# A change to a kernel

A Trainium2 kernel in raw Bass. Each change is traced through the code before it is run; then its result is given, and at the end why.

## The inputs

From the reference program:

~~~python
D_MODEL = 1024
BATCH = 1
SEQ = 512
DEPTH = 2
CHUNK = 64
N_MIXERS = 2
N_A_LAYERS = (DEPTH + 1) // 2
N_B_LAYERS = DEPTH // 2
SGU_CHUNK = 2 * CHUNK
SGU_HALF = D_MODEL
SGU_GROUPS = 16
SGU_GROUP_DIM = SGU_HALF // SGU_GROUPS
RWKV_HEAD_DIM = 64
RWKV_HEADS = D_MODEL // RWKV_HEAD_DIM
DECAY_LORA = 64
AAA_LORA = 64
GATE_LORA = 160
GN_EPS = 64e-5
N_SHIFT_MIX = 6
FFN_DIM = 2816
CONV_WIDTH = 3
RMS_EPS = 1e-6
DEPTH_2 = 1
GRID_W = 64
WIN_H_MAX = 8
WIN_W = 16
ATTN_HEADS = 8
ATTN_HEAD_DIM = 64
ATTN_WIDTH = ATTN_HEADS * ATTN_HEAD_DIM
DN_HEADS = 4
DN_HEAD_DIM = 128
DN_WIDTH = DN_HEADS * DN_HEAD_DIM
DN_CONV = 5
DN_CHUNK = 64
D_MIX = ATTN_WIDTH + DN_WIDTH
IN_COLS = 3 * ATTN_WIDTH + 4 * DN_WIDTH + 4 * DN_HEADS
N_GROUPS = 8
EXPERTS_PER_GROUP = 8
N_EXPERTS = N_GROUPS * EXPERTS_PER_GROUP
TOP_K_IN_GROUP = 2
D_EXPERT = D_MODEL // 4
MOE_BLOCK = 256
EPS = 1e-6
_drawn_inputs = setup_inputs
def setup_inputs(seed=0):
    out = dict(first_inputs(seed))
    for name, value in second_inputs(seed + 1).items():
        if name != "x":
            out[name + "_2"] = value
    return out
def setup_inputs(seed=0):
    import zlib
    import numpy as np
    out = dict(_drawn_inputs(seed))
    spreads = {}
    factors = {'sgu_g_v': 3.198,
     'rwkv_w1': 8.0,
     'rwkv_w2': 8.0,
     'rwkv_a1': 8.0,
     'rwkv_a2': 8.0,
     'rwkv_ln_b': 2.775,
     'ln1_g_2': 3.812,
     'attn_q_norm_g_2': 7.062,
     'attn_k_norm_g_2': 7.128,
     'attn_out_norm_g_2': 15.359,
     'dn_out_norm_g_2': 7.665,
     'ln2_g_2': 4.716,
     'router_group_b_2': 22.301,
     'router_expert_b_2': 16.935}
    for name, (base, spread) in spreads.items():
        noise = np.random.default_rng([zlib.crc32(name.encode()), seed]).standard_normal(out[name].shape)
        drawn = base * np.exp(spread * noise) if base else spread * noise
        out[name] = __import__('jax').numpy.asarray(drawn.astype(out[name].dtype))
    for name, factor in factors.items():
        out[name] = (out[name] * factor).astype(out[name].dtype)
    return out
~~~

## The kernel

This version passes the check below. Parts that the changes do not touch are left out, as marked.

~~~python
from contextlib import ExitStack
import numpy as np
import concourse.bass as bass
from concourse import mybir
F32 = mybir.dt.float32
F32R = mybir.dt.float32r
I32 = mybir.dt.int32
BF16 = mybir.dt.bfloat16
ALU = mybir.AluOpType
ACT = mybir.ActivationFunctionType
AX = mybir.AxisListType
MUL, ADD, SUB, MAX, MIN = ALU.mult, ALU.add, ALU.subtract, ALU.max, ALU.min
S = 512
D = 1024
KT = 8
# ... lines 16 to 80 left out
class Signal:
# ... lines 82 to 92 left out
    def mark(self, *key):
        return self.count(1, key)
    def landing(self, *key):
        return self.count(16, key)
    def also(self, *key):
        self.at[key] = self.n
# ... lines 99 to 102 left out
class Board:
# ... lines 104 to 106 left out
    def sem(self, name, engine):
        s = Signal(self, engine, self.ctx.enter_context(self.nc.semaphore(name)))
        self.signals.append(s)
# ... lines 110 to 132 left out
    def then_inc(self, sem, by):
        return self
# ... lines 135 to 140 left out
    def wait_ge(self, sem, value):
        if self.real and self.met.get(sem.num, 0) < value:
            self.met[sem.num] = value
            self.real.wait_ge(sem, value)
# ... lines 145 to 172 left out
def weaving(steps, width):
    steps, now = list(steps), []
    while steps or now:
        while steps and len(now) < width:
            now.append(steps.pop(0))
        for g in list(now):
            try:
                next(g)
# ... lines 181 to 183 left out
def weave(steps, width):
    for _ in weaving(steps, width):
        pass
def lay_in_turn(generators):
    left = list(generators)
    while left:
        for g in list(left):
            try:
                next(g)
# ... lines 193 to 197 left out
class Kit:
# ... lines 199 to 202 left out
        self.ps = ctx.enter_context(nc.psum_tensor("ps", [128, 8, 512], F32))
# ... lines 204 to 216 left out
    def lay(self, offset, *tensors):
        got = []
        for name, shape, *dt in tensors:
            t, offset = self.place(name, shape, dt[0] if dt else F32, offset)
            got.append(t)
        return *got, offset
    def dram(self, name, shape):
        return self.nc.dram_tensor(name, shape, F32, kind="Internal").ap()
# ... lines 225 to 232 left out
    def memory(self):
# ... lines 234 to 238 left out
        *ring, xs0 = self.lay(ring0, *((f"raw{i}", [128, 2048]) for i in range(2)),
                              *((f"w{x}{i}", [128, 2048], F32R) for x in "hl" for i in range(2)))
        self.RAW, self.WH, self.WL = ring[0:2], ring[2:4], ring[4:6]
        cut0 = xs0 - 32768
        self.XH, self.XL, base = self.lay(xs0, ("xh", [128, KT, S], F32R), ("xl", [128, KT, S], F32R))
# ... lines 244 to 249 left out
        self.AR, self.KB, self.LW, self.OMM, self.PC, q0 = self.lay(
            base, ("AR", [128, 2, KT, S]), ("KB", [128, KT, S]), ("LW", [128, KT, S]), ("OMM", [128, 48]), ("PC", [128, KT, 8]))
# ... lines 252 to 261 left out
        for i, at in enumerate((dict(TT=q0, RKB=q0 + 4096, AKV=q0 + 12288), dict(TT=cut0, RKB=cut0 + 4096, AKV=cut0 + 12288),
                                dict(TT=cut0 + 16384, RKB=ring0 + 8192, AKV=cut0 + 20480))):
            self.sets.append({x: self.lay(at[x], (f"q{x}{i}", shapes[x]))[0] for x in shapes})
# ... lines 265 to 301 left out
        for i in range(2):
            lg, pm, pt, x = self.lay(x, (f"LG{i}", [128, S]), (f"PM{i}", [128, S]), (f"PT{i}", [128, S]))
            self.LG.append(lg[:, :])
            self.PM.append(pm[:, :])
            self.PT.append(pt[:, :])
# ... lines 307 to 324 left out
        for s in range(2):
            a, o, x = self.lay(ring0 - 12288 + 4096 * s, (f"row{s}", [128, 4, 64]), (f"blk{s}", [128, 4, 2 * NP]))
            self.row.append(a)
            self.blk_of.append(o)
# ... lines 329 to 338 left out
    def weights(self):
        A = self.A
        items, self.first = [], {}
        def feed(name, n, kind="split", begin="split"):
            self.first[name] = len(items)
            for i in range(A[name].shape[0]):
                items.append((A[name][i], n, begin if i == 0 else kind))
        feed("sgu_u", 2048)
        feed("sgu_v", 2048)
        feed("sgu_o", 2048)
        feed("up0", 2048)
        feed("down0", 1408)
        feed("lora1", 1024)
        feed("rwkv_kr", 2048)
        feed("lora2a", 2048, begin="raw")
        feed("rwkv_v", 2048)
        feed("lora2b", 2048, begin="raw")
        feed("rwkv_o", 2048, begin="late")
        feed("up1", 2048)
        feed("down1", 1408)
        feed("in2_qk", 2048)
        feed("in2_v", 2048)
        feed("in2_ab", 1024)
        feed("in2_dn", 2048)
# ... lines 363 to 369 stand in the diff
        for i, (_, _, _, _, s) in enumerate(self.items):
            if s is not None:
                self.before[i] = held.get(s)
                held[s] = i
    def uses(self):
        self.u, at = {}, 0
        for name, n in (("n_mix0", 1), ("sgu_u", 8), *((f"sgu_v{i}", 4) for i in range(4)), ("sgu_mix", 8), ("sgu_o", 8),
                        ("n_ffn0", 1), ("up0", 44), ("down0", 8), ("n_mix1", 1), ("turn0", 1), ("turn1", 1), ("turn2", 2),
                        ("turn3", 8), ("turn4", 4), ("kk", 8), ("turn44", 4), ("lora_wa", 16), ("turn5", 2), ("rk0", 2),
                        ("turn52", 2), ("rk2", 2), ("turn54", 2), ("rk4", 2), ("turn56", 2), ("rk6", 2)):
            self.u[name] = at
# ... lines 381 to 387 stand in the diff
            at += n
        at = 0
        for name, n in (("dn_vk", 8), ("dn_q", 8), ("dn_inv", 20), ("dn_uv", 8), ("dn_w", 8)):
            self.u2[name] = 2000 + at
            at += n
        at = 0
        for name, n in (("sq_oo", 4), ("out2", 8), ("n_ln2", 1), ("route", 1), ("tok", 16), ("rank", 1), ("place", 1)):
            self.u2[name] = 3000 + at
            at += n
        self.u |= self.u2
    def signals(self):
        s = self.board.sem
        self.x_in = [s(f"x_in{i}", "DMA") for i in range(4)]
        self.const_in, self.sgu_in = s("const_in", "DMA"), s("sgu_in", "DMA")
        self.raw_in = [s(f"raw_in{i}", "DMA") for i in range(2)]
        self.h_out, self.h_in, self.r8_in, self.v_out = (s(x, "DMA") for x in ("h_out", "h_in", "r8_in", "v_out"))
        self.bias_in = [s(f"bias_in{i}", "DMA") for i in range(4)]
        self.v_in = [s(f"v_in{i}", "DMA") for i in range(4)]
        self.diag_out, self.inv_out = s("diag_out", "DMA"), s("inv_out", "DMA")
        self.diag_in = {x: s(f"diag_in_{x}", "DMA") for x in ("rw", "dn0", "dn1")}
        self.inv_in = {x: s(f"inv_in_{x}", "DMA") for x in ("rw", "dn0", "dn1")}
        for q in range(4):
# ... lines 410 to 418 left out
        (self.gemm_sum, self.norm_sum, self.mix_sum, self.scale_sum, self.solve_sum, self.recur_sum, self.group_sum, self.score_sum,
         self.turn_sum, self.value_sum, self.inside_sum, self.delta_sum, self.expert_sum) = (
            s(x, "PE") for x in ("gemm_sum", "norm_sum", "mix_sum", "scale_sum", "solve_sum", "recur_sum", "group_sum", "score_sum",
                                 "turn_sum", "value_sum", "inside_sum", "delta_sum", "expert_sum"))
        (self.w_high, self.x_high, self.square, self.rstd, self.act_out, self.act_mix, self.act_scale, self.act_solve, self.act_recur,
         self.act_group, self.act_attn, self.act_delta, self.act_expert) = (
            s(x, "ACT") for x in ("w_high", "x_high", "square", "rstd", "act_out", "act_mix", "act_scale", "act_solve", "act_recur",
                                  "act_group", "act_attn", "act_delta", "act_expert"))
        (self.w_low, self.x_low, self.sumsq, self.normed, self.dve_out, self.conv, self.dve_mix, self.dve_scale, self.dve_solve,
         self.dve_diag, self.dve_recur, self.dve_group, self.dve_attn, self.dve_delta, self.dve_route, self.dve_expert) = (
            s(x, "DVE") for x in ("w_low", "x_low", "sumsq", "normed", "dve_out", "conv", "dve_mix", "dve_scale", "dve_solve",
                                  "dve_diag", "dve_recur", "dve_group", "dve_attn", "dve_delta", "dve_route", "dve_expert"))
        (self.pool_sgu, self.pool_scale, self.pool_solve, self.pool_delta, self.pool_expert) = (
            s(x, "POOL") for x in ("pool_sgu", "pool_scale", "pool_solve", "pool_delta", "pool_expert"))
def load_weights(K, e, begin, end):
    for i in range(begin, end):
        src, n, _, r, _ = K.items[i]
        if i >= 2:
            if K.items[i - 2][2] == "raw":
                e.wait_ge(*K.gemm_sum("item", i - 2))
            else:
                e.wait_ge(*K.w_low(i - 2))
        e.dma_start(K.RAW[r][:, 0:n], src).then_inc(*K.raw_in[r].landing(i))
def weight_high(K, e, i):
    _, n, _, r, s = K.items[i]
    e.wait_ge(*K.raw_in[r](i))
    if K.before[i] is not None:
        e.wait_ge(*K.gemm_sum("item", K.before[i]))
    e.activation(K.WH[s][:, 0:n], K.RAW[r][:, 0:n], ACT.Copy).then_inc(*K.w_high.mark(i))
def weight_low(K, e, i):
    _, n, _, r, s = K.items[i]
    e.wait_ge(*K.w_high(i))
    e.tensor_tensor(K.WL[s][:, 0:n], K.RAW[r][:, 0:n], K.WH[s][:, 0:n].bitcast(F32), SUB).then_inc(*K.w_low.mark(i))
def next_high(K, e, i):
    if i + 1 < len(K.items) and K.items[i + 1][2] == "split":
        weight_high(K, e, i + 1)
def next_low(K, e, i):
    if i + 1 < len(K.items) and K.items[i + 1][2] == "split":
        weight_low(K, e, i + 1)
def gemm_pe(K, e, name, stage, nm, x_high, x_low, mt=2, at=0, ready=None, begin=0):
    use = K.u[stage if begin == 0 else f"{stage}{begin}"] - begin
    for i in range(begin // mt, (begin + nm) // mt):
        item = K.first[name] + at + i
        s = K.items[item][4]
        h = K.WH[s][:, 0:mt * 1024].rearrange("p (m k j) -> p m k j", m=mt, j=128)
        l = K.WL[s][:, 0:mt * 1024].rearrange("p (m k j) -> p m k j", m=mt, j=128)
        e.wait_ge(*K.w_low(item))
        for k in range(KT):
            if i == 0:
                e.wait_ge(*K.x_low(ready or stage, k))
            for q in range(mt):
                u = use + mt * i + q
                o = K.ps[:, u % 8]
                if k == 0:
                    for t in K.board.emptied(u - 8):
                        e.wait_ge(*t)
                e.matmul(o, h[:, q, k], x_high[:, k], start=k == 0, stop=False)
                e.matmul(o, h[:, q, k], x_low[:, k], start=False, stop=False)
                last = e.matmul(o, l[:, q, k], x_high[:, k], start=False, stop=k == KT - 1)
                if k == KT - 1:
                    last.then_inc(*K.gemm_sum.mark(stage, mt * i + q))
        K.gemm_sum.also("item", item)
def gemm_tok_pe(K, e, name, stage, chunks, cols, ready):
    for ch in chunks:
        item = K.first[name] + ch
        s = K.items[item][4]
        h = K.WH[s][:, 0:KT * cols].rearrange("p (k j) -> p k j", k=KT)
        l = K.WL[s][:, 0:KT * cols].rearrange("p (k j) -> p k j", k=KT)
        e.wait_ge(*K.w_low(item))
        e.wait_ge(*K.x_low(ready, KT - 1))
        for n in range(4):
# ... lines 490 to 493 left out
            for k in range(KT):
                xh, xl = K.XH[:, k, 128 * n:128 * n + 128], K.XL[:, k, 128 * n:128 * n + 128]
# ... lines 496 to 498 left out
            last.then_inc(*K.gemm_sum.mark(stage, ch, n))
        K.gemm_sum.also("item", item)
# ... lines 501 to 529 left out
def x_high_act(K, e, stage, k, x, token, high, free=()):
    e.wait_ge(*token)
    for t in free:
        e.wait_ge(*t)
    e.activation(high[:, k], x, ACT.Copy).then_inc(*K.x_high.mark(stage, k))
def x_low_dve(K, e, stage, k, x, high, low):
    e.wait_ge(*K.x_high(stage, k))
    e.tensor_tensor(low[:, k], x, high[:, k].bitcast(F32), SUB).then_inc(*K.x_low.mark(stage, k))
def norm_act(K, e, stage, split_as, free=()):
    rstd_act(K, e, stage)
    for k in range(KT):
        x_high_act(K, e, split_as, k, K.T[1 + k % 3], K.normed(stage, k), K.XH, free)
def norm_dve(K, e, stage, gain, gk, split_as):
    def scaled(k):
        if k > 2:
            e.wait_ge(*K.x_low(split_as, k - 3))
# ... lines 546 to 548 left out
    for k in range(KT):
        if k + 1 < KT:
            scaled(k + 1)
        x_low_dve(K, e, split_as, k, K.T[1 + k % 3], K.XH, K.XL)
def norm_in_place_dve(K, e, stage, gain, gk, free=()):
# ... lines 554 to 560 left out
def residual_dve(K, e, stage, norm, m):
    u = K.u[stage] + m
    e.wait_ge(*K.gemm_sum(stage, m))
# ... lines 564 to 573 left out
def last_square_act(K, e, m):
    e.wait_ge(*K.dve_out("down1", m))
# ... lines 576 to 578 left out
def last_residual_dve(K, e, m):
    u = K.u["down1"] + m
    e.wait_ge(*K.gemm_sum("down1", m))
    e.tensor_tensor(K.H[:, m], K.ps[:, u % 8], K.H[:, m], ADD).then_inc(*K.dve_out.mark("down1", m))
    K.board.empty(u, K.dve_out("down1", m))
# ... lines 584 to 608 left out
def last_norms_act(K, e):
    e.wait_ge(*K.normed("eps"))
    rows_rstd_act(K, e, "n_ln1", K.T[5], K.EE[:, 0:1])
    for k in range(KT):
        x_high_act(K, e, "in2_qk", k, K.T[1 + k % 3], K.normed("n_ln1", k), K.XH)
    rows_rstd_act(K, e, "n_fin", K.T[4], K.prm("eps"))
def last_norms_dve(K, e):
    def scaled(k):
        if k > 2:
            e.wait_ge(*K.x_low("in2_qk", k - 3))
# ... lines 619 to 623 left out
    for k in range(KT):
        if k + 1 < KT:
            scaled(k + 1)
        x_low_dve(K, e, "in2_qk", k, K.T[1 + k % 3], K.XH, K.XL)
# ... lines 628 to 631 left out
def sgu_sp(K, e):
# ... lines 633 to 638 left out
    load_weights(K, e, 0, 2)
# ... lines 640 to 647 left out
def sgu_pe(K, e):
    e.wait_ge(*K.const_in("consts"))
    norm_pe(K, e, "n_mix0")
    gemm_pe(K, e, "sgu_u", "sgu_u", KT, K.XH, K.XL)
# ... lines 652 to 669 left out
    gemm_pe(K, e, "sgu_o", "sgu_o", KT, K.XH, K.XL)
def sgu_act(K, e):
# ... lines 672 to 674 left out
    weight_high(K, e, 0)
    norm_act(K, e, "n_mix0", "sgu_u")
    for m in range(KT):
        if m % 2 == 0:
            next_high(K, e, K.first["sgu_u"] + m // 2)
        u = K.u["sgu_u"] + m
        e.wait_ge(*K.gemm_sum("sgu_u", m))
        e.activation(K.U[:, m], K.ps[:, u % 8], ACT.Gelu, bias=K.prm("bu", m)).then_inc(*K.act_out.mark("sgu_u", m))
        K.board.empty(u, K.act_out("sgu_u", m))
    for ch in range(4):
        next_high(K, e, K.first["sgu_v"] + ch)
# ... lines 686 to 699 left out
    for m in range(KT):
        x_high_act(K, e, "sgu_o", m, K.T[m % 4], K.dve_mix("y", m), K.XH, [K.gemm_sum("sgu_v", 3, 3)])
    for m in range(KT):
        if m % 2 == 0:
            next_high(K, e, K.first["sgu_o"] + m // 2)
        residual_act(K, e, "sgu_o", "n_ffn0", m)
    K.board.point("ACT", "sgu")
def sgu_dve(K, e):
# ... lines 708 to 710 left out
    weight_low(K, e, 0)
    norm_dve(K, e, "n_mix0", "mixg", 0, "sgu_u")
    for i in range(4):
        next_low(K, e, K.first["sgu_u"] + i)
    e.wait_ge(*K.sgu_in("bs"))
    for ch in range(4):
        next_low(K, e, K.first["sgu_v"] + ch)
        for n in range(4):
            u = K.u[f"sgu_v{ch}"] + n
            e.wait_ge(*K.gemm_sum("sgu_v", ch, n))
# ... lines 721 to 730 left out
    def gated(m):
        u = K.u["sgu_mix"] + m
        e.wait_ge(*K.mix_sum(m))
        if m >= 4:
            e.wait_ge(*K.x_low("sgu_o", m - 4))
# ... lines 736 to 749 left out
def ffn_pe(K, e, l):
# ... lines 751 to 754 left out
    for m in range(KT):
# ... lines 756 to 759 left out
        for part in range(2):
            item = K.first[down] + 2 * m + part
            h, lo = K.WH[K.items[item][4]], K.WL[K.items[item][4]]
            e.wait_ge(*K.w_low(item))
            for j in range(11):
                k = 11 * part + j
                if m == 0:
                    e.wait_ge(*K.x_low(down, k))
# ... lines 768 to 771 left out
            last.then_inc(*K.gemm_sum.mark(down, m, part))
# ... lines 773 to 775 left out
def ffn_act(K, e, l, norm):
# ... lines 777 to 779 left out
    for m in range(2 * FT):
# ... lines 781 to 785 left out
        e.wait_ge(*K.gemm_sum(up, m))
        if m < 6:
            e.wait_ge(*K.x_low(up, KT - 1))
        else:
            e.wait_ge(*K.x_low(down, i - 3))
# ... lines 791 to 852 left out
def mix_act(K, e, n):
    mu = 8 * TURNS[n][0]
    def copy(k):
# ... lines 856 to 858 left out
        else:
            e.wait_ge(*K.x_low(f"turn{(c - 6) // 8}", (c - 6) % 8))
# ... lines 861 to 887 left out
def project_pe(K, e):
# ... lines 889 to 893 left out
    for j in range(KT):
# ... lines 895 to 898 left out
        e.matmul(K.ps[:, u % 8], K.cst("blk", 128), K.AR[:, 0, j], start=True, stop=True).then_inc(*K.gemm_sum.mark("kk", j))
    gemm_pe(K, e, "rwkv_kr", "turn4", 4, *pair_of(K, 4), at=4, begin=4)
    item = K.first["lora2a"]
    raw = K.RAW[K.items[item][3]]
    e.wait_ge(*K.raw_in[K.items[item][3]](item))
    e.wait_ge(*K.act_out("turn1", 0))
    for m in range(KT):
# ... lines 906 to 909 left out
        e.matmul(K.ps[:, (u + 1) % 8], raw[64:128, 128 * m:128 * m + 128], K.HID[64:128, 1], start=True, stop=True).then_inc(
# ... lines 911 to 920 left out
def project_act(K, e):
# ... lines 922 to 925 left out
    def evict(n, m):
        dst, first, func = kinds[n]
        u = turn_use(K, n, m)
        e.wait_ge(*K.gemm_sum(f"turn{n}", m))
# ... lines 930 to 938 left out
    item = K.first["rwkv_kr"] + 4
# ... lines 940 to 942 left out
    for j in range(KT):
        e.wait_ge(*K.act_out("turn3", j))
        e.activation(K.AR[:, 0, j], K.KB[:, j], ACT.Square, scale=K.prm("kk", j)).then_inc(*K.square.mark("kk", j))
# ... lines 946 to 948 left out
    for j in range(KT):
        e.wait_ge(*K.dve_mix("kmax", j))
        e.activation(K.AR[:, 0, j], K.AR[:, 0, j], ACT.Ln, scale=float(2 ** 20)).then_inc(*K.rstd.mark("kk", j, "ln"))
    for j in range(KT):
        e.wait_ge(*K.rstd("kk", j, "ln"))
        e.activation(K.AR[:, 0, j], K.AR[:, 0, j], ACT.Exp, scale=-0.5).then_inc(*K.rstd.mark("kk", j, "r"))
    for m in range(4, 8):
        evict(4, m)
    item = K.first["rwkv_v"]
    weight_high(K, e, item)
    e.wait_ge(*K.x_low("turn5", KT - 1))
    for m in range(KT):
        u = K.u["lora_wa"] + 2 * m
        e.wait_ge(*K.gemm_sum("lora_wa", m))
# ... lines 963 to 980 left out
def project_dve(K, e):
# ... lines 982 to 991 left out
    item = K.first["rwkv_kr"] + 4
# ... lines 993 to 995 left out
    for j in range(KT):
        u = K.u["kk"] + j
        e.wait_ge(*K.gemm_sum("kk", j))
        e.tensor_scalar(K.AR[:, 0, j], K.ps[:, u % 8], 1e-24, None, MAX).then_inc(*K.dve_mix.mark("kmax", j))
# ... lines 1000 to 1002 left out
    for j in range(KT):
        e.wait_ge(*K.rstd("kk", j, "r"))
        e.scalar_tensor_tensor(K.AR[:, 0, j], K.KB[:, j], K.NK[:, j:j + 1], K.AR[:, 0, j], MUL, MUL).then_inc(*K.dve_mix.mark("kk", j))
    item = K.first["rwkv_v"]
# ... lines 1007 to 1030 left out
def key_gain_act(K, e, j):
# ... lines 1032 to 1035 left out
    elif j >= 2:
        e.wait_ge(*K.gemm_sum("lora_wa", KT - 1))
# ... lines 1038 to 1047 left out
def keys_dve(K, e, j):
# ... lines 1049 to 1061 left out
    e.scalar_tensor_tensor(bonus_room(K, j), K.AR[:, 1, j], K.prm("rk", j), k, MUL, MUL).then_inc(*K.dve_scale.mark(j, "rk"))
    e.scalar_tensor_tensor(a, K.AR[:, 0, j], -1.0, a, MUL, MUL).then_inc(*K.dve_scale.mark(j, "a"))
# ... lines 1064 to 1098 left out
def gate_pe(K, e):
    item = K.first["lora2b"]
    raw = K.RAW[K.items[item][3]]
    e.wait_ge(*K.raw_in[K.items[item][3]](item))
    e.wait_ge(*K.act_out("turn2", 1))
    for m in range(KT):
# ... lines 1105 to 1108 left out
        e.matmul(K.ps[:, b], raw[0:32, D + 128 * m:D + 128 * m + 128], K.HID[0:32, 3], start=False, stop=True).then_inc(
# ... lines 1110 to 1112 left out
def gate_act(K, e):
    for m in range(KT):
        e.wait_ge(*K.gemm_sum("lora_g", m))
# ... lines 1116 to 1120 left out
def diagonal_sp(K, e, name, MT, T, TT, n0, ready, free):
# ... lines 1122 to 1137 left out
    for r, p, c in SPOTS:
        for z, dst in enumerate((TT, T)):
            src = xd[16 * r:16 * r + 16, 256 * z:256 * z + 256].rearrange("a (i j) -> i a j", i=16)
            e.dma_start(dst[p, n0:n0 + 16, c], src).then_inc(*K.inv_in[name].landing(name, r, z))
# ... lines 1142 to 1153 left out
def diagonal_dve(K, e, name, lower, free):
    FB, X, PR, _, _ = K.blocks[name]
# ... lines 1156 to 1162 left out
        js = slice(0, i) if lower else slice(i + 1, 16)
# ... lines 1164 to 1176 left out
def nothing(steps):
    for _ in range(steps):
        yield
# ... lines 1180 to 1192 left out
def solve_sp(K, e, q):
# ... lines 1194 to 1209 left out
    for r, p, c in SPOTS:
        for z, dst in enumerate((TT, K.TN)):
            src = xd[16 * r:16 * r + 16, 256 * z:256 * z + 256].rearrange("a (i j) -> i a j", i=16)
            e.dma_start(dst[p, 0:16, c], src).then_inc(*K.inv_in[name].landing(name, r, z))
def solve_pool(K, e, q):
# ... lines 1215 to 1228 left out
    if q == 3:
        e.wait_ge(*K.recur_sum(0, 7, "u"))
# ... lines 1231 to 1285 left out
def front_act(K, e, q):
    s, MT, AKV = f"f{q}", K.MT[q % 2], set_of(K, q)["AKV"]
    if q == 0:
        e.wait_ge(*K.w_low(K.first["lora2b"] - 1))
# ... lines 1290 to 1319 left out
def front_dve(K, e, q):
# ... lines 1321 to 1335 left out
    yield from nothing(4)
def rows_dve(K, e, q):
    name = f"rw{q}"
    FB, X, PR, _, _ = K.blocks[name]
# ... lines 1340 to 1343 left out
        js = slice(i + 1, 16)
# ... lines 1345 to 1355 left out
    yield from nothing(5)
def back_pe(K, e, q):
# ... lines 1358 to 1391 left out
    yield from nothing(2)
def back_act(K, e, q):
    for l in (4, 5):
# ... lines 1395 to 1401 left out
        yield from nothing(4)
def back_dve(K, e, q):
    TT = set_of(K, q)["TT"]
    for l in (4, 5):
        yield from nothing(2)
        for i in range(2):
            names = ("T", "TT") if l == 4 else ("TT",)
            yield from nothing(len(names) - 1)
# ... lines 1410 to 1419 left out
    yield from nothing(2)
def abreast(*stretches):
    left = list(stretches)
    while left:
        for g in list(left):
            try:
                next(g)
# ... lines 1427 to 1430 left out
def recur_pe(K, e, q):
    z = set_of(K, q)
    K.board.point("PE", "recur", q)
    for t in K.board.all_at("recur", q):
        e.wait_ge(*t)
    e.wait_ge(*K.dve_solve(q, 5, 1, "TT"))
    e.wait_ge(*K.act_solve(q, "akv", 1))
    for ch in range(8):
        n, c = ch // 2, ch % 2
        P_ = slice(64 - 64 * c, 128 - 64 * c)
        f = 64 * ch
        e.wait_ge(*(K.dve_recur(q, "st", ch - 1) if ch else K.dve_recur(q, "zero")))
        for par in range(2):
            r = slice(64 * par, 64 * par + 64)
            for jl in range(2):
                j = 2 * q + jl
                e.matmul(K.ps[P_, par, 64 * jl:64 * jl + 64], K.AR[r, 0, j, f:f + 64], K.ST[r, jl], start=True, stop=True)
                last = e.matmul(K.ps[r, par, 256 + 64 * jl:256 + 64 * jl + 64], K.ST[r, jl], K.AR[r, 1, j, f:f + 64], start=True, stop=True)
        last.then_inc(*K.recur_sum.mark(q, ch, "a"))
        yield
        e.wait_ge(*K.dve_recur(q, "rh", ch))
        for par in range(2):
            for jl in range(2):
                hl = 2 * jl + par
                last = e.matmul(K.ps[P_, 2, 128 * par + 64 * jl:128 * par + 64 * jl + 64], z["TT"][P_, 4 * hl + n], K.RH[P_, par, jl],
                                start=True, stop=True)
        last.then_inc(*K.recur_sum.mark(q, ch, "u"))
        yield
        e.wait_ge(*K.act_recur(q, "u", ch))
        e.wait_ge(*K.act_recur(q, "v", ch))
        if ch:
            e.wait_ge(*K.dve_recur(q, "y", ch - 1))
        for par in range(2):
            r = slice(64 * par, 64 * par + 64)
            for jl in range(2):
                e.matmul(K.ps[r, 3, 64 * jl:64 * jl + 64], turned_keys(K, q, c)[:, n, 128 * jl + 64 * par:128 * jl + 64 * par + 64],
                         K.VU[:, c, par, jl], start=True, stop=True)
        for par in range(2):
            r = slice(64 * par, 64 * par + 64)
            for jl in range(2):
                it = 4 * (2 * jl + par) + n
                last = e.matmul(K.ps[r, 3, 128 + 64 * jl:192 + 64 * jl], K.VU[:, c, par, jl], z["RKB"][:, it, c], start=True, stop=True)
        last.then_inc(*K.recur_sum.mark(q, ch, "s"))
        yield
def recur_act(K, e, q):
    K.board.point("ACT", "recur", q)
    def values(ch):
        p = slice(64 * (ch % 2), 64 * (ch % 2) + 64)
        if ch > 1:
            e.wait_ge(*K.recur_sum(q, ch - 2, "s"))
        elif q:
            e.wait_ge(*K.recur_sum(q - 1, 7, "s"))
        e.activation(K.VU[p, ch % 2], K.VT[p, ch // 2, 256 * q:256 * q + 256].rearrange("p (j a v) -> p a j v", j=2, a=2),
                     ACT.Copy).then_inc(*K.act_recur.mark(q, "v", ch))
    for t in K.board.all_at("recur", q):
        e.wait_ge(*t)
    values(0)
    for ch in range(8):
        c = ch % 2
        P_ = slice(64 - 64 * c, 128 - 64 * c)
        if ch < 7:
            values(ch + 1)
        yield
        e.wait_ge(*K.recur_sum(q, ch, "u"))
        e.activation(K.VU[P_, c], K.ps[P_, 2, 0:256].rearrange("p (a j v) -> p a j v", a=2, j=2), ACT.Copy).then_inc(
            *K.act_recur.mark(q, "u", ch))
        yield
        yield
def recur_dve(K, e, q):
    z = set_of(K, q)
    K.board.point("DVE", "recur", q)
    for t in K.board.all_at("recur", q):
        e.wait_ge(*t)
    e.memset(K.ST[:, :, :], 0.0).then_inc(*K.dve_recur.mark(q, "zero"))
    for ch in range(8):
        n, c = ch // 2, ch % 2
        P_ = slice(64 - 64 * c, 128 - 64 * c)
        e.wait_ge(*K.recur_sum(q, ch, "a"))
        e.tensor_tensor(K.RH[P_], K.ps[P_, 0:2, 0:128].rearrange("p a (j v) -> p a j v", j=2),
                        z["AKV"][P_, n].rearrange("p (a j v) -> p a j v", a=2, j=2), ADD).then_inc(*K.dve_recur.mark(q, "rh", ch))
        if ch:
            e.wait_ge(*K.dve_recur(q, "y", ch - 1))
        for par in range(2):
            e.tensor_copy(K.Y1[64 * par:64 * par + 64], K.ps[64 * par:64 * par + 64, par, 256:384].rearrange("p (j v) -> p j v", j=2)).then_inc(
                *K.dve_recur.mark(q, "y1", ch, par))
        yield
        yield
        e.wait_ge(*K.recur_sum(q, ch, "s"))
        e.tensor_tensor(K.ST[:, :, :], K.ST[:, :, :], K.ps[:, 3, 0:128].rearrange("p (j v) -> p j v", j=2), ADD).then_inc(
            *K.dve_recur.mark(q, "sum", ch))
        e.wait_ge(*K.dve_recur(q, "sum", ch))
        e.tensor_tensor(K.ST[:, :, :], K.ST[:, :, :], K.PC[:, 2 * q:2 * q + 2, ch:ch + 1].to_broadcast([128, 2, 64]), MUL).then_inc(
            *K.dve_recur.mark(q, "st", ch))
        e.tensor_tensor(K.AR[:, 1, 2 * q:2 * q + 2, 64 * ch:64 * ch + 64], K.ps[:, 3, 128:256].rearrange("p (j v) -> p j v", j=2),
                        K.Y1[:, :, :], ADD).then_inc(*K.dve_recur.mark(q, "y", ch))
        yield
def group_bank(K, js, i):
    if 6 in js:
        return (K.u["late_groups"] + i) % 8
# ... lines 1530 to 1532 left out
def group_emptied(K, js, i):
# ... lines 1534 to 1538 left out
    first, i = EARLY_GROUPS[(g - 4) // 6], (g - 4) % 6
    return [K.dve_group(first[i], "centred") if i < 3 else K.act_group(first[i - 3], "ln")]
def group_pe(K, e, js):
    w = len(js)
    K.board.point("PE", "group", js[0])
    for i, j in enumerate(js):
        for t in group_emptied(K, js, i):
            e.wait_ge(*t)
        e.wait_ge(*K.dve_recur(j // 2, "y", 7))
        e.matmul(K.ps[:, group_bank(K, js, i)], K.cst("blk", 128), K.AR[:, 1, j], start=True, stop=True).then_inc(*K.group_sum.mark(j, "mean"))
    yield
    yield
    for i, j in enumerate(js):
        for t in group_emptied(K, js, w + i):
            e.wait_ge(*t)
        e.wait_ge(*K.act_group(j, "square"))
        e.matmul(K.ps[:, group_bank(K, js, w + i)], K.cst("blk", 128), group_room(K, js, i), start=True, stop=True).then_inc(
            *K.group_sum.mark(j, "var"))
    yield
    yield
    for _ in range(8 if w == 3 else 5):
        yield
def group_act(K, e, js):
    w = len(js)
    K.board.point("ACT", "group", js[0])
    for t in K.board.all_at("group", js[0]):
        e.wait_ge(*t)
    yield
    for i, j in enumerate(js):
        e.wait_ge(*K.dve_group(j, "centred"))
        e.activation(group_room(K, js, i), K.AR[:, 1, j], ACT.Square).then_inc(*K.act_group.mark(j, "square"))
    yield
    yield
    for i, j in enumerate(js):
        e.wait_ge(*K.group_sum(j, "var"))
        e.activation(group_room(K, js, i), K.ps[:, group_bank(K, js, w + i)], ACT.Ln, bias=K.prm("gneps"), scale=1.0 / 64).then_inc(
            *K.act_group.mark(j, "ln"))
        if 6 in js:
            K.board.empty(K.u["late_groups"] + w + i, K.act_group(j, "ln"))
    for i, j in enumerate(js):
        x = group_room(K, js, i)
        e.wait_ge(*K.act_group(j, "ln"))
        e.activation(x, x, ACT.Exp, scale=-0.5).then_inc(*K.act_group.mark(j, "r"))
    yield
    for _ in range(8 if w == 3 else 5):
        yield
def group_dve(K, e, js):
    w = len(js)
    K.board.point("DVE", "group", js[0])
    for i, j in enumerate(js):
        y = K.AR[:, 1, j]
        e.wait_ge(*K.group_sum(j, "mean"))
        e.scalar_tensor_tensor(y, K.ps[:, group_bank(K, js, i)], -1.0 / 64, y, MUL, ADD).then_inc(*K.dve_group.mark(j, "centred"))
        if 6 in js:
            K.board.empty(K.u["late_groups"] + i, K.dve_group(j, "centred"))
    yield
    yield
    yield
    yield
    last = 6 in js
    def gated(i, j):
        x, y = group_room(K, js, i), K.AR[:, 1, j]
        e.wait_ge(*K.act_group(j, "r"))
        e.tensor_tensor(x, x, y, MUL).then_inc(*K.dve_group.mark(j, "normed"))
        yield
        e.wait_ge(*K.dve_group(j, "normed"))
        e.tensor_scalar(x, x, K.prm("lnw", j), K.prm("lnb", j), MUL, ADD).then_inc(*K.dve_group.mark(j, "affine"))
        yield
        e.wait_ge(*K.dve_group(j, "affine"))
        e.tensor_tensor(x, x, K.LW[:, j], ADD).then_inc(*K.dve_group.mark(j, "bonus"))
        yield
        e.wait_ge(*K.dve_group(j, "bonus"))
        e.tensor_tensor(x if last else y, x, K.G[:, j], MUL).then_inc(*K.dve_group.mark(j, "gated"))
        if last:
            yield
            x_low_dve(K, e, "rwkv_o", j, x, K.XH, K.XL)
    yield from weaving([gated(i, j) for i, j in enumerate(js)], 2)
EARLY_GROUPS = (range(0, 3), range(3, 6))
LATE_GROUP = range(6, 8)
# ... lines 1618 to 1635 stand in the diff
        solve_pool(K, e, q)
def rwkv_pe(K, e):
    project_pe(K, e)
    first = front_pe(K, e, 0)
    for _ in range(4):
        next(first)
    values_pe(K, e)
    weave([first], 1)
    weave([front_pe(K, e, 1), gate_pe(K, e)], 2)
# ... lines 1645 to 1656 stand in the diff
    for _ in range(4):
        next(first)
    values_act(K, e)
    weave([first], 1)
    weave([front_act(K, e, 1), gate_act(K, e)], 2)
# ... lines 1662 to 1680 stand in the diff
    weave([front_dve(K, e, 0)], 1)
    second = front_dve(K, e, 1)
    for _ in range(6):
        next(second)
    weave([second, rows_dve(K, e, 0)], 2)
    weave([back_dve(K, e, 0)], 1)
# ... lines 1687 to 1704 stand in the diff
    e.dma_start(K.R8[:, :, :], K.A["rows8"]).then_inc(*K.r8_in.landing("rows"))
    e.wait_ge(*K.gemm_sum("in2_qk", 0))
    load_bias(K, e, 0)
    load_weights(K, e, K.first["in2_dn"], K.first["out2"])
    e.wait_ge(*K.gemm_sum("in2_dn", 15))
    for b in range(1, 4):
        load_bias(K, e, b)
def load_bias(K, e, b):
    e.dma_start(K.BT[b][:, :, :].rearrange("p h j -> p (h j)"), K.A["bias"][b]).then_inc(*K.bias_in[b].landing(b))
def layer2_pool(K, e):
    e.wait_ge(*K.act_out("in2_v", 1, 3))
    e.dma_start(K.vd.rearrange("(n p) f -> p n f", p=128), K.AV[:, :, :]).then_inc(*K.v_out.landing("v"))
    e.wait_ge(*K.v_out("v"))
    for b in range(4):
        if b == 2:
            e.wait_ge(*K.gemm_sum("in2_dn", 15))
        for half in range(2):
            src = K.vd.rearrange("(r c) f -> r c f", c=64)[4 * half:4 * half + 4, COL0[b]:COL0[b] + 32]
            e.dma_start(K.AVB[b][:, half], src).then_inc(*K.v_in[b].landing(b, half))
def squares_pe(K, e, name, of):
    for m in range(8):
# ... lines 1726 to 1730 left out
def layer2_pe(K, e):
    last_norms_pe(K, e)
    gemm_pe(K, e, "in2_qk", "in2_qk", 8, K.XH, K.XL)
# ... lines 1734 to 1736 left out
    gemm_pe(K, e, "in2_ab", "in2_ab", 1, K.XH, K.XL, mt=1, ready="in2_qk")
    gemm_pe(K, e, "in2_dn", "in2_dn", 2, K.XH, K.XL, ready="in2_qk")
# ... lines 1739 to 1743 left out
        last = e.transpose(K.ps[:, u % 8, 16 * n:16 * n + 16], ab_room(K)[:, 128 * n:128 * n + 128], K.cst("ident", 128)[0:16, 0:16])
    last.then_inc(*K.gemm_sum.mark("ab_turned"))
    gemm_pe(K, e, "in2_dn", "in2_dn", 10, K.XH, K.XL, ready="in2_qk", begin=2)
    squares_pe(K, e, "sq_kq", "ones")
    gemm_pe(K, e, "in2_dn", "in2_dn", 2, K.XH, K.XL, ready="in2_qk", begin=12)
# ... lines 1749 to 1759 left out
    gemm_pe(K, e, "in2_dn", "in2_dn", 2, K.XH, K.XL, ready="in2_qk", begin=14)
# ... lines 1761 to 1787 left out
def layer2_act(K, e):
    last_norms_act(K, e)
    for m in range(8):
        if m % 2 == 0:
            next_high(K, e, K.first["in2_qk"] + m // 2)
        u = K.u["in2_qk"] + m
        e.wait_ge(*K.gemm_sum("in2_qk", m))
        dst, src = K.QK[:, m], K.ps[:, u % 8]
        if m < 4:
            dst, src = dst.rearrange("p (b r c) -> p r b c", b=4, r=8), src.rearrange("p (r b c) -> p r b c", r=8, b=4)
        e.activation(dst, src, ACT.Copy).then_inc(*K.act_out.mark("in2_qk", m))
# ... lines 1799 to 1801 left out
    def values(ch):
        next_high(K, e, K.first["in2_v"] + ch)
        for n in range(4):
            u = K.u[f"in2_v{ch}"] + n
            e.wait_ge(*K.gemm_sum("in2_v", ch, n))
# ... lines 1807 to 1812 left out
    next_high(K, e, K.first["in2_ab"])
# ... lines 1814 to 1822 left out
    def middle_tap(m):
        u = dn_use(K, m)
        e.wait_ge(*K.gemm_sum("in2_dn", m))
        if m < 5:
            e.wait_ge(*K.x_low("in2_qk", KT - 1))
# ... lines 1828 to 1830 left out
    next_high(K, e, K.first["in2_dn"])
    for i in range(6):
        middle_tap(2 * i)
        middle_tap(2 * i + 1)
        next_high(K, e, K.first["in2_dn"] + i + 1)
# ... lines 1836 to 1853 left out
    for m in range(12, 16):
        u = dn_use(K, m)
        e.wait_ge(*K.gemm_sum("in2_dn", m))
# ... lines 1857 to 1868 left out
def layer2_dve(K, e):
    last_norms_dve(K, e)
    next_low(K, e, K.first["in2_qk"])
    last_norm_in_place_dve(K, e)
    for i in range(1, 4):
        next_low(K, e, K.first["in2_qk"] + i)
    for i in range(2):
        next_low(K, e, K.first["in2_v"] + i)
    next_low(K, e, K.first["in2_ab"])
    u = K.u["in2_ab"]
    e.wait_ge(*K.gemm_sum("in2_ab", 0))
# ... lines 1880 to 1882 left out
    next_low(K, e, K.first["in2_dn"])
    for m in range(12):
# ... lines 1885 to 1887 left out
        for step, (dst, src, tap) in enumerate(((slice(2, S), slice(0, S - 2), 0), (slice(1, S), slice(0, S - 1), 1),
# ... lines 1889 to 1891 left out
            e.scalar_tensor_tensor(z[:, dst], o[:, src], K.prm("dncw", 12 * tap + m), z[:, dst], MUL, ADD).then_inc(
                *K.conv.mark("in2_dn", m, step))
        K.board.empty(u, K.conv("in2_dn", m, 3))
        if m % 2:
            next_low(K, e, K.first["in2_dn"] + m // 2 + 1)
# ... lines 1897 to 1900 left out
        if m == 2:
            u = K.u["ab_turned"]
            e.wait_ge(*K.gemm_sum("ab_turned"))
# ... lines 1904 to 1938 left out
def attention_turns():
    order = []
    for i in range(len(WORK) + 4):
        if 1 <= i < len(WORK) + 1:
            order.append(("turn", i - 1))
        if i >= 4 and WORK[i - 4][1] == 3:
            order.append(("rows", WORK[i - 4][0]))
    return order
AT_ORDER = attention_turns()
AT_USE = {key: n for n, key in enumerate(AT_ORDER)}
def at_emptied(K, key):
# ... lines 1950 to 1952 left out
    kind, i = AT_ORDER[n]
    if kind == "turn":
# ... lines 1955 to 1989 left out
def inside_dve(K, e):
# ... lines 1991 to 2019 left out
    yield from nothing(2)
    yield from lay_in_turn(diagonal_dve(K, e, f"dn{d}", not d, []) for d in range(2))
def inside_pool(K, e):
    yield from nothing(16)
# ... lines 2024 to 2431 left out
def out2_act(K, e):
# ... lines 2433 to 2436 left out
    for k in range(4):
        e.activation(K.XH[:, k], K.AT[:, k], ACT.Copy).then_inc(*K.x_high.mark("out2", k))
# ... lines 2439 to 2446 left out
        e.activation(K.T[h], K.T[h], ACT.Exp, scale=-0.5).then_inc(*K.rstd.mark("sq_oo", h, "r"))
# ... lines 2448 to 2454 left out
def out2_dve(K, e):
# ... lines 2456 to 2460 left out
    for h in range(4):
# ... lines 2462 to 2465 left out
        e.scalar_tensor_tensor(x, x, K.prm("dng"), K.ZG[:, h], MUL, MUL).then_inc(*K.dve_delta.mark("gated", h))
# ... lines 2467 to 2507 left out
        last = e.matmul(K.ps[:, b, 256:320], K.cst("ones", 128), mm[:, m], start=m == 0, stop=m == 3)
# ... lines 2509 to 2536 left out
def route_dve(K, e):
    R = K.r
    mark = K.dve_route.mark
# ... lines 2540 to 2647 left out
    e.tensor_copy(K.SRC[:, :], fm[:, :]).then_inc(*mark("src"))
# ... lines 2649 to 2676 left out
def load_gate_up(K, e, i, index=None):
    slot = i % 5
    for half, name in enumerate(("e_gate", "e_up")):
        w = K.A[name]
        if i < 64:
            src = w[i].rearrange("(p k) n -> p k n", p=128)
        else:
            src = None if index is None else w[bass.ds(index, 1)].rearrange("a (p k) n -> p (a k) n", p=128)
        if i >= 5:
            e.wait_ge(*K.expert_sum("hidden", (i - 5) // 2))
        e.dma_start(K.EGU[slot][:, half], src).then_inc(*K.egu_in[slot].landing(i, half))
def load_down(K, e, i, index=None, counted=True):
    slot = i % 4
    w = K.A["e_down"]
    if i < 64:
        src = w[i].rearrange("(p j) n -> p j n", p=128)
    else:
        src = None if index is None else w[bass.ds(index, 1)].rearrange("a (p j) n -> p (a j) n", p=128)
    if i >= 4:
        e.wait_ge(*K.expert_sum("down", (i - 4) // 2))
    e.dma_start(K.ED[slot][:, :, :], src).then_inc(*(K.ed_in[slot].landing(i) if counted else (K.ed_in[slot].sem, 16)))
# ... lines 2698 to 2776 left out
        last = e.transpose(K.ps[:, 2, 128 * j:128 * j + 128], v[:, j], K.cst("ident", 128))
# ... lines 2778 to 2812 left out
    before = {s: s.n for s in K.board.signals}
# ... lines 2814 to 2816 left out
def over_the_counts(K, e, engine, body, last=None):
# ... lines 2818 to 2853 left out
        K.regs[engine] = e.real.value_load(K.OVI[0:1, NOV:NOV + 1], min_val=0, max_val=NOV)
# ... lines 2855 to 2961 left out
def experts_pool(K, e):
# ... lines 2963 to 2968 left out
    e.wait_ge(*K.dve_route("src"))
# ... lines 2970 to 3044 left out
        K = Kit(nc, ctx, A, out)
        K.skipped, K.regs, K.index = {}, {}, {}
# ... lines 3047 to 3178 left out
~~~

## The check

Each version is built for the chip and then run in the instruction-level simulator with its race detector on. The run must end, and the outputs must be finite and agree with the reference within bounds. A version can fail by a data race, a semaphore race, a deadlock, NaN or inf, wrong values, a read of memory that it has not written, or a refusal by the build. The simulator fills memory that was never written with NaN and refuses most reads of bytes that still belong to an earlier tile. The race detector takes semaphore waits and drains, with what follows from them, as order. Queue order serves between TensorE's matmuls and transposes, except in the row-tile case below; on another engine it does not order a compute instruction's write after an earlier compute instruction's read, whatever the distance. It also counts as data races, when nothing orders them, two engines on one PSUM bank and 32-partition quadrant, reads included; two matmuls from different row tiles of one tiling mode into one bank and quadrant; and two Pool instructions in which different Q7 cores both read or both write the same 16 partitions, the cores being counted from each operand's start partition. A wait on an engine's compute instruction covers its earlier compute instructions. Most reads of SBUF or PSUM bytes last written under another tensor's name are refused, padding included.

## Change 1, to the kernel above

~~~diff
--- before.py
+++ after.py
@@ -363,7 +363,7 @@
         feed("out2", 2048, begin="late")
         self.items, ns = [], 0
         for i, (src, n, kind) in enumerate(items):
-            self.items.append((src, n, kind, i % 2, None if kind == "raw" else ns % 2))
+            self.items.append((src, n, kind, (i + (i >= self.first["rwkv_o"])) % 2, None if kind == "raw" else ns % 2))
             ns += kind != "raw"
         held = {}
         self.before = {}
@@ -381,7 +381,7 @@
             at += n
         at = 0
         self.u2 = {}
-        for name, n in (("late_groups", 4), ("rwkv_o", 8), ("n_ffn1", 1), ("up1", 44), ("down1", 8),
+        for name, n in (("late_groups", 4), ("rwkv_o", 4), ("rwkv_o4", 4), ("n_ffn1", 1), ("up1", 44), ("down1", 8),
                         ("n_ln1", 1), ("n_fin", 1), ("in2_qk", 8), ("in2_v0", 4), ("sq_qk", 8), ("in2_v1", 4), ("in2_ab", 1), ("in2_dn", 2),
                         ("ab_turned", 1), ("in2_dn2", 10), ("sq_kq", 8), ("in2_dn12", 2), ("dn_sc", 1), ("in2_dn14", 2)):
             self.u2[name] = 1000 + at
@@ -1618,18 +1618,63 @@
 def chain(*stretches):
     for s in stretches:
         yield from s
+def output_rows_act(K, e, js):
+    for j in js:
+        x_high_act(K, e, "rwkv_o", j, K.AR[:, 1, j], K.dve_group(j, "gated"), K.XH)
+        yield
+def output_rows_dve(K, e, js):
+    for j in js:
+        e.wait_ge(*K.act_recur(3, "v", 2 * (j // 2) + 1))
+        x_low_dve(K, e, "rwkv_o", j, K.AR[:, 1, j], K.XH, K.XL)
+        yield
+def output_weights_act(K, e):
+    e.wait_ge(*K.recur_sum(2, 7, "s"))
+    weight_high(K, e, K.first["rwkv_o"])
+    yield
+def output_weights_dve(K, e):
+    weight_low(K, e, K.first["rwkv_o"])
+    yield
+def output_pe(K, e):
+    def products(i, ks):
+        item = K.first["rwkv_o"] + i
+        s = K.items[item][4]
+        h, l = (x[s][:, :].rearrange("p (m k j) -> p m k j", m=2, j=128) for x in (K.WH, K.WL))
+        e.wait_ge(*K.w_low(item))
+        for k in ks:
+            e.wait_ge(*K.x_low("rwkv_o", k))
+            for q in range(2):
+                o = K.ps[:, (K.u["rwkv_o"] + 2 * i + q) % 8]
+                e.matmul(o, h[:, q, k], K.XH[:, k], start=k == 0, stop=False)
+                e.matmul(o, h[:, q, k], K.XL[:, k], start=False, stop=False)
+                last = e.matmul(o, l[:, q, k], K.XH[:, k], start=False, stop=k == KT - 1)
+                if k == KT - 1:
+                    last.then_inc(*K.gemm_sum.mark("rwkv_o", 2 * i + q))
+        if k == KT - 1:
+            K.gemm_sum.also("item", item)
+    late = group_pe(K, e, LATE_GROUP)
+    next(late)
+    products(0, range(0, 3))
+    next(late)
+    next(late)
+    products(0, range(3, 6))
+    products(1, range(0, 6))
+    products(0, range(6, 8))
+    products(1, range(6, 8))
+    gemm_pe(K, e, "rwkv_o", "rwkv_o", 4, K.XH, K.XL, begin=4)
 def rwkv_sp(K, e):
     project_sp(K, e)
     for q in range(4):
         solve_sp(K, e, q)
     e.wait_ge(*K.h_out("hs"))
     e.wait_ge(*K.recur_sum(2, 7, "s"))
+    e.wait_ge(*K.gemm_sum("item", K.first["lora2b"]))
+    load_weights(K, e, K.first["rwkv_o"], K.first["rwkv_o"] + 1)
     e.dma_start(K.H[:, 0:6], K.hs[:, 0:6]).then_inc(*K.h_in.landing("most"))
     for t in K.board.all_at("rwkv"):
         e.wait_ge(*t)
-    load_weights(K, e, K.first["rwkv_o"], K.first["rwkv_o"] + 1)
+    load_weights(K, e, K.first["rwkv_o"] + 1, K.first["rwkv_o"] + 2)
     e.dma_start(K.H[:, 6:8], K.hs[:, 6:8]).then_inc(*K.h_in.landing("hs"))
-    load_weights(K, e, K.first["rwkv_o"] + 1, K.first["up1"])
+    load_weights(K, e, K.first["rwkv_o"] + 2, K.first["up1"])
 def rwkv_pool(K, e):
     project_pool(K, e)
     for q in range(4):
@@ -1645,12 +1690,11 @@
     weave([back_pe(K, e, 0)], 1)
     for q in range(3):
         weave([recur_pe(K, e, q), chain(front_pe(K, e, q + 2) if q < 2 else nothing(12), back_pe(K, e, q + 1))], 2)
-    weave([recur_pe(K, e, 3), chain(*(group_pe(K, e, js) for js in EARLY_GROUPS))], 2)
+    weave([recur_pe(K, e, 3), chain(group_pe(K, e, EARLY_GROUPS[0]), nothing(4), group_pe(K, e, EARLY_GROUPS[1]))], 2)
     K.board.point("PE", "rwkv")
     for t in K.board.all_at("rwkv"):
         e.wait_ge(*t)
-    weave([group_pe(K, e, LATE_GROUP)], 1)
-    gemm_pe(K, e, "rwkv_o", "rwkv_o", KT, K.XH, K.XL)
+    output_pe(K, e)
 def rwkv_act(K, e):
     project_act(K, e)
     first = front_act(K, e, 0)
@@ -1662,19 +1706,25 @@
     weave([back_act(K, e, 0)], 1)
     for q in range(3):
         weave([recur_act(K, e, q), chain(front_act(K, e, q + 2) if q < 2 else nothing(12), back_act(K, e, q + 1))], 2)
-    weave([recur_act(K, e, 3), chain(*(group_act(K, e, js) for js in EARLY_GROUPS))], 2)
+    weave([recur_act(K, e, 3), chain(group_act(K, e, EARLY_GROUPS[0]), output_rows_act(K, e, EARLY_GROUPS[0]),
+                                     output_weights_act(K, e), group_act(K, e, EARLY_GROUPS[1]),
+                                     output_rows_act(K, e, EARLY_GROUPS[1]))], 2)
     K.board.point("ACT", "rwkv")
     for t in K.board.all_at("rwkv"):
         e.wait_ge(*t)
-    weight_high(K, e, K.first["rwkv_o"])
-    weave([group_act(K, e, LATE_GROUP)], 1)
+    late = group_act(K, e, LATE_GROUP)
+    next(late)
+    next(late)
+    next_high(K, e, K.first["rwkv_o"])
+    weave([late], 1)
     for j in LATE_GROUP:
         x_high_act(K, e, "rwkv_o", j, group_room(K, LATE_GROUP, j - 6), K.dve_group(j, "gated"), K.XH)
-    for j in range(6):
-        x_high_act(K, e, "rwkv_o", j, K.AR[:, 1, j], K.dve_group(j, "gated"), K.XH)
+    next_high(K, e, K.first["rwkv_o"] + 1)
     for m in range(KT):
-        if m % 2 == 0:
-            next_high(K, e, K.first["rwkv_o"] + m // 2)
+        if m == 2:
+            next_high(K, e, K.first["rwkv_o"] + 2)
+        if m == 6:
+            next_high(K, e, K.first["rwkv_o"] + 3)
         residual_act(K, e, "rwkv_o", "n_ffn1", m)
 def rwkv_dve(K, e):
     project_dve(K, e)
@@ -1687,18 +1737,23 @@
     for q in range(3):
         beside = abreast(front_dve(K, e, q + 2) if q < 2 else nothing(12), rows_dve(K, e, q + 1))
         weave([recur_dve(K, e, q), chain(beside, back_dve(K, e, q + 1))], 2)
-    weave([recur_dve(K, e, 3), chain(*(group_dve(K, e, js) for js in EARLY_GROUPS))], 2)
+    weave([recur_dve(K, e, 3), chain(group_dve(K, e, EARLY_GROUPS[0]), output_rows_dve(K, e, EARLY_GROUPS[0]),
+                                     output_weights_dve(K, e), group_dve(K, e, EARLY_GROUPS[1]),
+                                     output_rows_dve(K, e, EARLY_GROUPS[1]))], 2)
     K.board.point("DVE", "rwkv")
     for t in K.board.all_at("rwkv"):
         e.wait_ge(*t)
-    weight_low(K, e, K.first["rwkv_o"])
-    weave([group_dve(K, e, LATE_GROUP)], 1)
-    for j in range(6):
-        x_low_dve(K, e, "rwkv_o", j, K.AR[:, 1, j], K.XH, K.XL)
+    late = group_dve(K, e, LATE_GROUP)
+    next(late)
+    next_low(K, e, K.first["rwkv_o"])
+    weave([late], 1)
+    next_low(K, e, K.first["rwkv_o"] + 1)
     e.wait_ge(*K.h_in("hs"))
     for m in range(KT):
-        if m % 2 == 0:
-            next_low(K, e, K.first["rwkv_o"] + m // 2)
+        if m == 2:
+            next_low(K, e, K.first["rwkv_o"] + 2)
+        if m == 6:
+            next_low(K, e, K.first["rwkv_o"] + 3)
         residual_dve(K, e, "rwkv_o", "n_ffn1", m)
 def layer2_sp(K, e):
     load_weights(K, e, K.first["in2_qk"], K.first["in2_dn"])
~~~

### Trace

1. Hunks in order.
- `items`: the RAW slot becomes `(i + (i >= first["rwkv_o"])) % 2`; this touches RAW and `raw_in` for every item from `rwkv_o` on.
- `uses`: `rwkv_o` 8 becomes `rwkv_o` 4 plus `rwkv_o4` 4.
- New helpers: `output_rows_*` (XH, XL, AR), `output_weights_*` (WH, WL, RAW), `output_pe` (PSUM banks, `gemm_sum`).
- `rwkv_sp`: item f = `first["rwkv_o"]` is loaded before the "rwkv" point, f+1 right after it.
- `rwkv_pe`: `nothing(4)` between the early groups; `output_pe` at the end.
- `rwkv_act` and `rwkv_dve`: rows and weights join the recurrence weave; the later weight splits move.

2. RAW slots. Counting from the uses and `mt`: 4+4+4+22+16 items, 4 of `lora1`, 8 of `rwkv_kr`, 1, 4, 1 give f = 68, if each lora2 is one tensor. Item 66 (last `rwkv_v`) used RAW0 and item 67 (`lora2b`) RAW1. Item 68 now takes RAW1 and 69 takes RAW0.
`load_weights` tests item i-2, which is the wrong predecessor exactly at the seam. For 68 the previous tenant is 67, and the added `e.wait_ge(*K.gemm_sum("item", K.first["lora2b"]))` covers it. For 69 the previous tenant is 66, whose `w_low` SP already waited on when loading 68. From 70 on, i-2 shares the slot again.

3. Does anything else live in RAW1? `ring0 + 8192` is RAW1, and set 2 puts its RKB there. The PE reads it as `z["RKB"]` in the matmuls before `recur_sum.mark(q, ch, "s")`. SP waits `recur_sum(2, 7, "s")` before the load, so with set 2 serving q=2 its readers are finished. The body of `set_of` is left out; three sets and `q + 2` lookahead suit q=3 returning to set 0 at `q0`.

4. Splitting item 68 during recurrence 3. Non-raw items before it: 66, so s=0. `cut0 = xs0 - 32768` is WH0; set 1 covers WH0 and WH1, while set 2's TT and AKV cover WL0. `output_weights_act` waits `recur_sum(2, 7, "s")`, then `weight_high` waits RAW and the former WH0 GEMM. DVE's WL0 write waits `w_high`. Is DVE's own old AKV read ordered before it? The PE waited on `dve_recur(q, "rh", ch)` before "u", and "s" is later on the PE, so the chain includes that read.

5. XL written early. VT is read by ACT as `K.VT[p, ch // 2, ...]`. The new `act_recur(3, "v", 2 * (j // 2) + 1)` fits VT[:, n] of 4096 bytes lying over XL slices 2n and 2n+1. j=0 waits v1, j=2 waits v3, j=5 waits v5; chunks 2n and 2n+1 are both done by then. The placement lines of VT and G are left out. The XH write waits `dve_group(j, "gated")`, which would cover G[:, j] there. The printed lines show no other owner.

6. Weave rounds. Recurrence chunk ch takes rounds 3ch+1 to 3ch+3. A three-wide group takes 12 rounds on each engine: PE 4+8, ACT 4+8, DVE 4 plus eight weaving rounds if each pass yields once. Then rows take rounds 13 to 15 and weights round 16, matched on the PE by `nothing(4)`. The second group opens at 17 everywhere; rows 3 to 5 fall at 29 to 31.

7. Can these rounds deadlock? At round 13 DVE issues `rh` of ch 4, then waits v1 (ACT round 1) and `x_high` 0 (ACT round 13). ACT there waits "gated" 0 from DVE round 8, and `values(5)` waits "s" of ch 3 from PE round 12. At 15, j=2 waits v3 from ACT round 7. At 16 DVE waits `w_high`; ACT waits SP's load, which depends on nothing in recurrence 3. At 17 ACT waits PE's point, whose last recurrence work is "u" of ch 5; that needs `rh` 5 of DVE round 16. No cycle remains.

8. PSUM in `output_pe`. `late_groups` is 1000 to 1003, banks 0 to 3: means in 0 and 1, variances in 2 and 3. `rwkv_o` 1004 gives banks 4 to 7, `rwkv_o4` 1008 gives banks 0 to 3. `products` has no `emptied` wait: are the early groups' readers of banks 4 to 7 done? The PE waits `K.board.all_at("rwkv")` first, after the ACT and DVE points that follow those groups. Items 0 and 1 interleave but occupy separate banks; the Trainium skill's PSUM page confines a start's clearing to one 2 KiB bank, so partial sums survive.

9. PE sequence. First `next(late)` gives the means, the next two reach the variances. Then `products(1, range(0, 6))` needs `w_low(69)`: ACT issues `next_high` after the squares, DVE its low part after "centred". `products(0, range(6, 8))` needs rows 6 and 7, which DVE produces in `weave([late], 1)` from ACT's two copies. Neither needs a later PE instruction. `also` runs only when k ends at 7, directly after that item's last mark.

10. The tail: `gemm_pe(..., 4, begin=4)` uses `K.u["rwkv_o4"] - 4` = 1004 and i = 2, 3, so uses 1008 to 1011 and keys 4 to 7. `emptied(1000..1003)` was set by "centred" and "ln". The skipped i == 0 row waits were made in `products`. `residual_dve` computes 1004+m, and the total stays 8, so `n_ffn1` remains 1012.

11. Later weights. Item 70 high waits GEMM item 68, whose products require nothing after it on ACT. At m == 2 item 71 waits GEMM 69; at m == 6 item 72 waits GEMM 70, after residuals 0 to 5. SP loads 70 after `w_low(68)` and 71 after `w_low(69)`, both issued earlier on DVE. `h_in("hs")` is reached by SP before those loads.

12. Late-stage overlap. WH1 and WL1 are filled while the late group runs; ACT and DVE have passed `all_at("rwkv")`, so the recurrence sets are finished. Where `group_room` puts its rows is left out, as are tiles that later layers lay over RAW with the flipped parity.

13. Weighing: no printed line yields a race, a cycle or a wrong index. The riskiest new access is the XL write during recurrence 3, closed by the `act_recur(3, "v", ...)` wait; the RAW1 seam is closed by the explicit `lora2b` wait. The residual risk is hidden placement of rooms and later tiles. The forecast is that the version passes.

Verdict before the run: it passes the check (chance of passing: 72 in 100).

### Result

The version passed the check.

## Why change 1 passed

A near version deadlocked:

~~~text
DeadlockException: Deadlock detected!
simulate(): machine quiescent with 22 timeline(s) still parked — deadlock:
  core 0 I-13717: parked on SemWait { wait: SyncWait { sync_type: semaphore, id: 156, ant_name: Some("recur_sum"), wait_mode: sem_ge_imm, wait_value: Some(88), wait_reg: None }, receive_overhead_ns: 7 }
  core 0 I-16979: parked on SemWait { wait: SyncWait { sync_type: semaphore, id: 156, ant_name: Some("recur_sum"), wait_mode: sem_ge_imm, wait_value: Some(89), wait_reg: None }, receive_overhead_ns: 8 }
[cut]
~~~

From that version to this one:

~~~diff
--- before.py
+++ after.py
@@ -1691,5 +1691,5 @@
     for q in range(3):
         weave([recur_pe(K, e, q), chain(front_pe(K, e, q + 2) if q < 2 else nothing(12), back_pe(K, e, q + 1))], 2)
-    weave([recur_pe(K, e, 3), chain(*(group_pe(K, e, js) for js in EARLY_GROUPS))], 2)
+    weave([recur_pe(K, e, 3), chain(group_pe(K, e, EARLY_GROUPS[0]), nothing(4), group_pe(K, e, EARLY_GROUPS[1]))], 2)
     K.board.point("PE", "rwkv")
     for t in K.board.all_at("rwkv"):
~~~

The easiest place to break is the matching of yields between engines in the last `weave`. ACT and DVE now spend four extra rounds (three rows, one weight split) between the early groups. `nothing(4)` keeps the PE in step with them.

Recurrence 3 starts with `recur_sum` at 72, three marks per chunk, so 88 is chunk 5's "a" and 89 its "u". These belong to PE rounds 16 and 17.

Without the padding, the PE opens the second group at round 13. At round 15 it parks on `act_group(j, "square")` for j = 3, before issuing chunk 5's "a". ACT reaches that square only in round 18, after waiting for "u" (89) in round 17. DVE waits for "a" (88) in round 16. The message shows the waits on 88 and 89; the PE's wait is cut off, so its place is likely, read from the code.

With the padding, the PE opens the group at round 17 and wants the square at round 19, when chunk 5's "a" and "u" are already issued. The square needs "centred" from DVE round 17, which needs the round 17 mean.

The rule comes from the code: each engine executes its woven waits in program order, so a wait placed ahead of its producer's prerequisite closes a cycle.

On a chip. No chip run of this version is shown, and a pass in the simulator leaves that open.

The trace in hindsight. The forecast was right. Steps 6 and 7 decided it: the 12-round groups, the four extra rounds "matched on the PE by `nothing(4)`", and the round 13 to 17 waits all recount correctly. Step 7 did not follow the PE's own wait on `act_group(j, "square")`, now at round 19 against ACT's round 18; by the code, that wait is where the near version's PE parks.

Step 3 left `set_of` open, step 5 the placement of VT and G, and step 12 `group_room` and later tiles. Steps 2 and 6 also lean on left-out lines, for the lora2 shapes and `weaving`'s yield. The pass settles these for the simulator only.

To carry over. When work is added to one engine's woven generator, count the yields on every engine and check that no wait lands ahead of an instruction which its producer's engine must first see completed.
